# A change to a kernel

A Trainium2 kernel in raw Bass. Each change is traced through the code before it is run; then its result is given, and at the end why.

## The inputs

From the reference program:

~~~python
D_MODEL = 1024
BATCH = 1
SEQ = 512
DEPTH = 1
DEC_BATCH = 8
DEC_SEQ = 4
PAST_LEN = 4096
PAGE_SIZE = 128
W_MIX = 512
N_BRANCH = 4
RG_BLOCKS = 8
RG_BLOCK = W_MIX // RG_BLOCKS
RG_CONV = 4
RG_C = 8.0
CONF_CONV = 31
POOL_WINDOWS = (2, 4, 8, 16)
POOL_GROUPS = len(POOL_WINDOWS)
POOL_GW = W_MIX // POOL_GROUPS
POOL_BUF = max(POOL_WINDOWS) - 1
SC_CONV = 3
D_FF = -(-8 * D_MODEL // (3 * 256)) * 256
IN_COLS = 8 * W_MIX + N_BRANCH * D_MODEL
ALPHA = (2 * DEPTH) ** 0.25
BETA = (8 * DEPTH) ** -0.25
LN_EPS = 1e-5
kernel_name = "hybrid_rglru_conformer_pool_shortconv_decode_step"
~~~

The reference program's inputs, by name, type and shape:

~~~text
x_prompt: float32 [1, 512, 1024]
x_sample: float32 [8, 4, 1024]
state_rglru_h: float32 [1, 8, 512]
state_rglru_conv: float32 [1, 8, 3, 512]
state_conformer_conv: float32 [1, 8, 30, 512]
state_pool: float32 [1, 8, 15, 512]
state_shortconv: float32 [1, 8, 2, 512]
w_in: float32 [1, 1024, 8192]
rg_conv_w: float32 [1, 4, 512]
rg_conv_b: float32 [1, 512]
rg_w_a: float32 [1, 8, 64, 64]
rg_b_a: float32 [1, 512]
rg_w_x: float32 [1, 8, 64, 64]
rg_b_x: float32 [1, 512]
rg_lambda: float32 [1, 512]
cf_conv_w: float32 [1, 31, 512]
cf_conv_b: float32 [1, 512]
cf_ln_g: float32 [1, 512]
cf_ln_b: float32 [1, 512]
pool_w: float32 [1, 4, 128, 128]
pool_scale: float32 [1, 512]
sc_conv_w: float32 [1, 3, 512]
w_branch: float32 [1, 4, 512, 1024]
w_out: float32 [1, 1024, 1024]
ln1_g: float32 [1, 1024]
ln1_b: float32 [1, 1024]
w_ff_gate: float32 [1, 1024, 2816]
w_ff_up: float32 [1, 1024, 2816]
w_ff_down: float32 [1, 2816, 1024]
ln2_g: float32 [1, 1024]
ln2_b: float32 [1, 1024]
~~~

## The kernel

This version passes the check below. Parts that the changes do not touch are left out, as marked.

~~~python
from contextlib import ExitStack
import concourse.bass as bass
from concourse import mybir
F32 = mybir.dt.float32
F32R = mybir.dt.float32r
ALU = mybir.AluOpType
ACT = mybir.ActivationFunctionType
ds = bass.ds
P = 128
D = 1024
W = 512
SEQ = 512
B, T = 8, 4
NT = SEQ + B * T
HALF = NT // 2
FF = 2816
KD, KW, KF = D // P, W // P, FF // P
RING = 4
# ... lines 19 to 21 left out
A_X, A_GATE, B_VAL, B_GATE, C_IN, D_B, D_C, D_H = range(8)
IN_ORDER = (B_VAL, B_GATE, D_C, D_H, D_B, C_IN, A_X, A_GATE)
GATE_COL = 8 * W
BRANCH_ORDER = (3, 2, 0, 1)
U_MIX = KW * 8
# ... lines 27 to 34 stand in the diff
U_END = U_DOWN + 3 * KD
T_FF = U_OUT // 2
T_DOWN = T_FF + 2
M_CONV, M_SC, M_H = 0, B * (RG_TAPS - 1), B * (RG_TAPS - 1) + B * (SC_TAPS - 1)
V_RGW = M_H + B
# ... lines 40 to 46 left out
class Chain:
# ... lines 48 to 56 left out
    def enter(self, i, per):
        self.start += self.local if isinstance(self.base, int) else 0
        self.base, self.local, self.per = i * per + self.start, 0, per
    def leave(self, count):
        assert self.local == self.per, (self.local, self.per)
        self.start += self.per * count
        self.base, self.local = self.start, 0
# ... lines 64 to 66 left out
def build(nc, i_, o_):
    with ExitStack() as ctx:
        def sem(name):
            return ctx.enter_context(nc.semaphore(name))
        CH = NT * 4
        base = (nc.sbuf_base + 63) // 64 * 64
        top = [base]
        def take(nbytes):
            at = top[0]
            top[0] += (nbytes + 31) // 32 * 32
            assert top[0] <= nc.sbuf_usable_end, (name_of[0], top[0], nc.sbuf_usable_end)
            return at
        name_of = [""]
        def at(name, shape, dt, offset):
            name_of[0] = name
            return nc.alloc_sbuf_tensor_at(name, shape, dt, offset=offset)
# ... lines 83 to 93 left out
        at_f = take(KD * CH)
        at_s = take(4 * CH)
# ... lines 96 to 99 left out
        confT = new("confT", [P, KW, B * 30], F32)
        poolT = new("poolT", [P, KW, B * POOL_BUF], F32)
# ... lines 102 to 107 left out
        h_last = new("h_last", [P, KW, 1 + B], F32)
        at_r = top[0]
        merged = at("merged", [P, KD, NT], F32, at_f)
        S = [at(f"scr{j}", [P, NT], F32, at_s + j * CH) for j in range(4)]
# ... lines 112 to 117 left out
        at_sig = take(2 * CH)
        at_u = take(5 * CH)
        at_st = at_u + 4 * 400
# ... lines 121 to 123 left out
        sig = [at(f"sig{j}", [P, NT], F32, at_sig + j * CH) for j in range(2)]
        sq_th = at("sq_th", [P, KW, NT], F32, at_u)
        pool_t = at("pool_t", [P, KW, NT], F32, at_u)
        bsq = at("bsq", [P, KW, NT], F32, at_s)
        at_sm = at_r + 6 * KW * CH + 3 * KW * CH
        b_std = at("b_std", [P, NT], F32, at_v)
        b_mean = at("b_mean", [P, NT], F32, at_u + 4 * CH)
        b_tmp = at("b_tmp", [P, NT], F32, at_s + 2 * CH)
        assert CH <= 4 * KW * B * 30
        packed = at("packed", [P, 400], F32, at_u)
        GS = KD // 2 * HALF * 4
        at_xc = at_r + 6 * KW * CH
        prod = at("prod", [P, NT], F32, at_sm + 2 * GS)
        g_kept_1, g_kept_2, g_kept_5 = (at(n, [P, HALF], F32, o) for n, o in (
            ("g_kept_1", at_sm + 2 * GS + CH), ("g_kept_2", at_v + GS), ("g_kept_5", at_xc + GS)))
        assert 2 * GS + CH + HALF * 4 <= 2 * 12 * P * 4 and GS + HALF * 4 <= 4 * KW * B * (30 + POOL_BUF)
        xm_hi = at("xm_hi", [P, KD, NT], F32R, at_r + 4 * KW * CH)
        xm_lo = at("xm_lo", [P, KD, NT], F32R, at_r + 7 * KW * CH)
        g_sum_hi = [at(f"g_sum_hi{j}", [P, KD // 2, HALF], F32R, at_r + j * GS) for j in range(4)]
        g_sum_lo = [at(f"g_sum_lo{j}", [P, KD // 2, HALF], F32R, o)
                    for j, o in enumerate((at_sm, at_sm + GS, at_v, at_xc))]
        made_at = ((at_f + 4 * CH, at_f + 6 * CH),) * 2 + ((at_u, at_u + 2 * CH),) * 2
        g_made = [at(f"g_made{j}", [P, KD // 2, HALF], F32, made_at[j][0]) for j in range(4)]
        g_made_lo = [at(f"g_made_lo{j}", [P, KD // 2, HALF], F32R, made_at[j][0]) for j in range(4)]
        g_made_hi = [at(f"g_made_hi{j}", [P, KD // 2, HALF], F32R, made_at[j][1]) for j in range(4)]
# ... lines 149 to 164 stand in the diff
        rsq0, rsq1, acc_r, acc_q, mean_h, tmp_h = (
            at(n, [P, HALF], F32, at_s + j * HALF * 4) for j, n in enumerate(
                ("rsq0", "rsq1", "acc_r", "acc_q", "mean_h", "tmp_h")))
        rsq = (rsq0, rsq1)
        hid = at("hid", [P, KF, NT], F32, at_r + KF * CH)
        h_lo = at("h_lo", [P, KF, NT], F32R, at_r + KF * CH)
        h_hi_a = at("h_hi_a", [P, KD, NT], F32R, at_f)
        h_hi_b = at("h_hi_b", [P, KF - KD, NT], F32R, at_r)
        assert at_r + 2 * KF * CH <= nc.sbuf_usable_end
# ... lines 174 to 176 left out
        at_k = at_r + (KF - KD) * CH
        r_tok = at("r_tok", [P, NTILE, D], F32, at_k)
        assert at_k + 4 * NTILE * D <= at_r + KF * CH
        at_t = at_r + 2 * KF * CH
        rs_tok = at("rs_tok", [B * T, D], F32, at_t)
        g_row = at("g_row", [P, D], F32, at_t + 4 * D)
        b_row = at("b_row", [P, D], F32, at_v)
        assert 4 * D <= 4 * KW * B * (30 + POOL_BUF) and at_t + 8 * D <= nc.sbuf_usable_end
        KH = KD // 2
# ... lines 186 to 192 left out
        assert at_r + 2 * SB + 6 * WB <= at_r + KF * CH
# ... lines 194 to 197 left out
        up_1, up_2, gate_1, gate_2, kept_1, kept_2, kept_5 = (
            at(n, [P, HALF], F32, at_s + j * HALF * 4) for j, n in enumerate(
                ("up_1", "up_2", "gate_1", "gate_2", "kept_1", "kept_2", "kept_5")))
        def nth(q, d, per=1):
            return q * per + d if isinstance(q, int) else q[0] * (2 * per) + (q[1] * per + d)
        def has(q, back):
            return not isinstance(q, int) or q >= back
        def landed(q):
            half = q // 2 if isinstance(q, int) else q[0] + q[1] // 2
            return half * 16 + 16 * (LANDED_Q + 1)
        def hidden(q):
            return q + 2 if isinstance(q, int) else q[0] * 2 + (q[1] + 2)
        x_tok = at("x_tok", [P, SEQ // P, D], F32, at_y)
        at_i = at_y + SEQ // P * D * 4
        xs_tok = at("xs_tok", [B * T, D], F32, at_i)
        misc_tok = at("misc_tok", [M_ROWS, W], F32, at_i + 4 * D)
        conf_tok = at("conf_tok", [120, 2, W], F32, at_i + 4 * D + 4 * W)
        pool_tok = at("pool_tok", [120, W], F32, at_i + 4 * D + 12 * W)
        ln_tok = at("ln_tok", [32, P], F32, at_i + 4 * D + 16 * W)
        sm_raw = at("sm_raw", [P, 12, P], F32, at_i + 4 * D + 16 * W + 4 * P)
        assert at_i + 4 * D + 16 * W + 4 * P + 48 * P <= at_y + 6 * KW * CH
        PAD_A, PAD_B, PAD_C, PAD_D = RG_TAPS - 1, CF_TAPS - 1, POOL_BUF, SC_TAPS - 1
        t2 = [at_f]
        def pad(name, n, dt=F32):
            off = t2[0]
            t2[0] += (4 * n + 31) // 32 * 32
            assert t2[0] <= at_s + 4 * CH, name
            return at(name, [P, n], dt, off)
        def padded(w):
            return w + SEQ + B * (w + T)
# ... lines 228 to 235 left out
        assert at_st + 4 * 9 * P + 4 * padded(PAD_C) <= at_u + 5 * CH
# ... lines 237 to 244 left out
            return aux[:, 2 * s:2 * s + 2, 0:HALF]
        g_ps = main[:, 0:2, :].rearrange("p a n -> p (a n)")
        b_ps = aux[:, 2:4, :].rearrange("p a n -> p (a n)")
        LAST = ((2, NTILE + 1, 2 * P, NT), (0, 2, 0, 2 * P))
        SPLIT = SEQ // 2
# ... lines 250 to 256 stand in the diff
            return ap.rearrange("p (h n) -> p h n", h=2)
        def steps(ap):
            return ap.rearrange("p (b t) -> p b t", b=B)
        def pr(buf, w, first, n=SEQ):
            return buf[:, first:first + n]
        def sa(buf, w, first, n=T, b0=0, b1=B):
            return steps(buf[:, w + SEQ:w + SEQ + B * (w + T)])[:, b0:b1, first:first + n]
# ... lines 264 to 275 left out
        w_hi_ready, w_lo_ready = sem("w_hi_ready"), sem("w_lo_ready")
        unit_done = sem("unit_done")
        tile_out = [sem("tile_out0"), sem("tile_out1")]
# ... lines 279 to 282 left out
        dve = sem("dve_steps")
# ... lines 284 to 290 left out
        ya_ready, yb_ready = sem("ya_ready"), sem("yb_ready")
# ... lines 292 to 318 left out
        gt1_ready, gt2_ready, gt3_ready, gt4_ready, gt_hi_ready, gt_lo_ready = map(
            sem, ("gt1_ready", "gt2_ready", "gt3_ready", "gt4_ready", "gt_hi_ready", "gt_lo_ready"))
# ... lines 321 to 346 left out
        def _(sp):
            nc.disable_value_cache = True
            def unit(u, s, src):
                if not (isinstance(u, int) and u < RING):
                    sp.wait_ge(w_lo_ready, u - (RING - 1))
                sp.dma_start(raw[s][:, 0:src.shape[1], :], src).then_inc(raw_landed[s], 16)
            def in_col(idx, c):
                return w_in[:, :, ds(IN_ORDER[idx] * W + c * P, P)]
            sp.dma_start(xs_tok[:, :], x_s).then_inc(x_landed[4], 16)
            unit(0, 0, in_col(0, 0))
            for j in range(SEQ // P):
                sp.dma_start(x_tok[:, j, :], x_p[:, j, :]).then_inc(x_landed[j], 16)
            for idx in range(1, RING - 1):
                unit(idx, idx, in_col(idx, 0))
            small = ((misc_tok[M_CONV:M_SC, :], rows3(i_["state_rglru_conv"])),
# ... lines 362 to 376 left out
                     (pool_tok[:, :], rows3(i_["state_pool"]))) + tuple(
                         (ln_tok[8 * j:8 * j + 8, :], i_[n].rearrange("a (k p) -> (a k) p", p=P))
                         for j, n in enumerate(("ln1_g", "ln1_b", "ln2_g", "ln2_b")))
            assert len(small) == N_SMALL
            for dst, src in small:
                sp.dma_start(dst, src).then_inc(small_landed, 16)
            unit(RING - 1, RING - 1, in_col(RING - 1, 0))
            sp.wait_ge(sm_zeroed, 1)
            for k0, name in ((0, "rg_w_a"), (KW, "rg_w_x")):
                w = i_[name].rearrange("a (c two) i j -> (a two) i c j", two=2)
                for two in range(2):
                    q = slice(64 * two, 64 * two + 64)
                    sp.dma_start(sm_raw[q, k0:k0 + KW, q], w[two]).then_inc(sm_landed, 16)
            sp.dma_start(sm_raw[:, 2 * KW:3 * KW, :],
                         i_["pool_w"].rearrange("a g i j -> i (a g) j")).then_inc(sm_landed, 16)
            with sp.Fori(1, KW - 1 + 1) as c_1:
# ... lines 393 to 403 left out
            def spill(j, part):
                ready, src = ((g_hi_ready, g_made_hi), (g_lo_ready, g_made_lo))[part]
                sp.wait_ge(ready, j + 1)
                sp.dma_start(kept_sums[2 * j + part], src[j][:, :, :].bitcast(F32)).then_inc(spilled[j], 16)
            def bring_back(j, part):
                if part == 0:
                    sp.wait_ge(unit_done, U_MIX + 16)
                elif j < 2:
                    sp.wait_ge(side_done, 3 * KW)
# ... lines 413 to 423 stand in the diff
                if k == 11:
                    spill(0, 0)
                    spill(0, 1)
                elif k == 13:
# ... lines 428 to 434 left out
                    spill(3, 0)
                    spill(3, 1)
                elif 21 <= k <= 24:
                    bring_back(k - 21, 0)
# ... lines 439 to 445 stand in the diff
                        sp.wait_ge(gt4_ready, g)
                    unit(u + mm, mm, gate_cols(n, i, mm))
                if g == 0:
                    bring_back(3, 1)
                for mm in range(2):
                    unit(u + 2 + mm, 2 + mm, branch_cols(n, i, 1 - mm))
            sp.wait_ge(h_copied, 1)
            sp.dma_start(rows2(o_["prompt_h"]), h_rows[0:1, :]).then_inc(stored, 16)
            sp.dma_start(rows2(o_["sample_h"]), h_rows[1:1 + B, :]).then_inc(stored, 16)
            sp.wait_ge(gt4_ready, GATE_QUADS)
            with sp.Fori(1, KD // RING + 1) as i_1:
# ... lines 457 to 462 left out
            for q in range(2):
                sp.wait_ge(w_lo_ready, U_FF + 2 * q + 2)
                for j, w in enumerate((w_g, w_u)):
                    sp.dma_start(raw[2 * q + j][:, :, :], w[:, :, (q + 2) * P:(q + 3) * P])\
                      .then_inc(raw_landed[2 * q + j], 16)
            with sp.Fori(1, QUADS // 2) as i:
                for p in range(2):
                    sp.wait_ge(right_lo_ready, i * 2 + (p - 1))
                    for j, w in enumerate((w_g, w_u)):
                        sp.dma_start(raw[2 * p + j][:, :, :], w[:, :, ds(i * (2 * P) + (p + 2) * P, P)])\
                          .then_inc(raw_landed[2 * p + j], 16)
            for m in range(KD):
                k = 0
                for part, n in enumerate(DOWN_SPLIT):
                    j = 3 * m + part
                    if j < RING:
                        sp.wait_ge(right_lo_ready, QUADS - 1 + j // 2)
                    if j == 2 * RING:
                        sp.wait_ge(stored, 2 * 16)
                        sp.wait_ge(p4_done, QUADS)
                        for dst, name in ((g_row, "ln2_g"), (b_row, "ln2_b")):
                            sp.dma_start(dst[:, :], i_[name].to_broadcast([P, D])).then_inc(row_vecs, 16)
                    unit(U_DOWN + j, j % RING, w_d[:, k:k + n, m * P:m * P + P])
                    k += n
            for rdy, cnt, dst, src in (
# ... lines 488 to 493 left out
                sp.wait_ge(rdy, cnt)
                sp.dma_start(dst, src).then_inc(stored, 16)
            sp.wait_ge(stored, 16 * 9)
            sp.wait_ge(tails_stored, 1 + 9 * 16 * KW)
            nc.disable_value_cache = False
        @block.gpsimd
        def _(pool):
# ... lines 501 to 517 left out
            def lo(u, s, n):
                pool.wait_ge(w_hi_ready, u + 1)
                pool.tensor_tensor(w_lo[s][:, 0:n, :], raw[s][:, 0:n, :], w_hi[s][:, 0:n, :].bitcast(F32),
                                   ALU.subtract).then_inc(w_lo_ready, 1)
            for u in range(RING):
                lo(u, u, 8)
# ... lines 524 to 556 left out
            for c in range(KW):
                for j in range(8):
                    u = RING + 8 * c + j
                    lo(u, u % RING, 8 if u < U_MIX else (8, KW)[u % 2])
# ... lines 561 to 573 left out
            for u in range(RING):
                lo(U_MIX + RING + u, u, (8, KW)[u % 2])
            pool.wait_ge(bsq_ready, 1)
            after(link(pool.tensor_tensor(bsq[:, 0, :], bsq[:, 0, :], bsq[:, 1, :], ALU.add)))
            link(pool.tensor_tensor(bsq[:, 0, :], bsq[:, 0, :], bsq[:, 2, :], ALU.add))
            after(link(pool.tensor_tensor(bsq[:, 1, :], bconv[:, 0, :], bconv[:, 1, :], ALU.add)))
            link(pool.tensor_tensor(bsq[:, 0, :], bsq[:, 0, :], bsq[:, 3, :], ALU.add))
            after(link(pool.tensor_tensor(bsq[:, 1, :], bsq[:, 1, :], bconv[:, 2, :], ALU.add)))
            pool.tensor_tensor(bsq[:, 1, :], bsq[:, 1, :], bconv[:, 3, :], ALU.add).then_inc(bsq_summed, 1)
# ... lines 583 to 588 stand in the diff
                pool.tensor_tensor(dst[:, :, :], raw[s][:, :, :], src_hi[:, :, :].bitcast(F32),
                                   ALU.subtract).then_inc(w_lo_ready, 1)
            def x1_lo(h, k):
                cols = slice(h * HALF, (h + 1) * HALF)
                pool.wait_ge(x1_hi_ready, h * KD + k + 1)
                pool.tensor_tensor(x_lo[:, k, cols], merged[:, k, cols], x_hi[:, k, cols].bitcast(F32),
                                   ALU.subtract).then_inc(x1_lo_ready, 1)
            for u in range(RING):
                lo(U_OUT + u, u, 8)
            for m in range(RING):
                lo_to(U_OUT + RING + m, wx_lo[m], wx_hi[m], m)
            lo(U_FF, 0, 8)
            lo(U_FF + 1, 1, 8)
            for k in range(KD):
                x1_lo(0, k)
                if k % 4 == 3:
                    lo(U_FF + 2 + k // 4, 2 + k // 4, 8)
            for k in range(KD):
                x1_lo(1, k)
            with pool.Fori(0, KD // 4) as i:
                for j in range(12):
                    lo(i * 12 + (U_DOWN + j), j % RING, DOWN_SPLIT[j % 3])
            pool.wait_ge(row_vecs, 32)
            for n, (j, cols) in enumerate(((3, slice(0, D)), (2, slice(D // 2, D)), (1, slice(D // 2, D)))):
# ... lines 613 to 618 left out
        def _(act):
            def hi(u, s):
                count = (u // RING) * 16 + 16 if isinstance(u, int) else u_quot(u, s)
                if isinstance(u, int) and u >= U_DOWN:
# ... lines 623 to 715 left out
            with act.Fori(0, KW - 1) as c:
# ... lines 717 to 751 left out
            def gt_high(g, j):
                act.wait_ge((gt1_ready, gt2_ready, gt4_ready)[j], g + 1)
                if not (isinstance(g, int) and g == 0):
                    act.wait_ge((gp5_done, gp6_done, gp4_done)[j], g)
                act.activation(gt_hi[j][:, :, :], gt[j][:, :, :], ACT.Copy).then_inc(gt_hi_ready, 1)
# ... lines 757 to 761 left out
            def branch_high(i):
                act.wait_ge(bsig_ready, i + 1)
                act.activation(Y_C[:, i, :], bconv[:, i, :], ACT.Copy).then_inc(byhi_ready, 1)
            def gate_quad(q, i, last=False):
                u, g = i * 4 + (U_MIX + 16 * q), quad_of(q, i)
                first = isinstance(g, int) and g == 0
                def keep(done, kept, bank, out, free):
                    act.wait_ge(done, g + 1)
                    if not first:
                        act.wait_ge(free, g)
                    act.activation(kept[:, :], main[:, bank, 0:HALF], ACT.Copy).then_inc(out, 1)
# ... lines 773 to 778 stand in the diff
                used(u, 0)
                act.wait_ge(gc11_ready, g + 1)
                act.activation(sig[0][:, 0:HALF], sig[0][:, 0:HALF], ACT.Sigmoid)
                if not last:
                    act.wait_ge(gt3_ready, g + 2)
                used(u + 1, 1)
                act.wait_ge(gc22_ready, g + 1)
                act.activation(sig[1][:, :], sig[1][:, :], ACT.Sigmoid).then_inc(tile_out[0], 1)
                if q == 2:
                    branch_high(i)
                used(u + 2, 2)
                act.wait_ge(gp4_done, g + 1)
                act.activation(sig[0][:, HALF:NT], main[:, 0, 0:HALF], ACT.Sigmoid).then_inc(tile_out[0], 1)
# ... lines 792 to 798 stand in the diff
                gate(u, 0, 0)
                if jobs:
# ... lines 801 to 807 stand in the diff
                used(u + 1, 1)
                if jobs:
                    side(4 * (i - 1) + 1)
                if tails:
                    store_tails(KW - 1)
# ... lines 813 to 824 stand in the diff
                if jobs:
                    side(4 * (i - 1) + 2)
                used(u + 3, 3)
                if jobs:
                    side(4 * (i - 1) + 3)
            act.wait_ge(lam_ready, 1)
            act.activation(spv[:, 1, :], spv[:, 0, :], ACT.Exp).then_inc(z_ready, 1)
            pairs(0, 0, tails=True)
            act.wait_ge(tile_out[1], U_MIX // 2 + 2)
# ... lines 834 to 836 left out
            for i in range(1, KD // 2):
                pairs(0, i, jobs=True)
            act.wait_ge(th_ready, KW)
            for j in (2, 3):
                act.wait_ge(spilled[j], 2 * 16)
# ... lines 842 to 851 stand in the diff
            with act.Fori(0, 3) as i:
                gate_quad(3, i)
            gate_quad(3, 3, last=True)
            def square(h, m):
                act.wait_ge(r_ready, h * KD + m + 1)
# ... lines 857 to 982 left out
            with act.Fori(1, QUADS // 2 - 1) as i:
# ... lines 984 to 1012 left out
            def rows(m):
# ... lines 1014 to 1016 left out
                act.activation(rs_tok[:, m * P:m * P + P], aux[0:B * T, 2 + m % 2, 0:P], ACT.Copy)\
# ... lines 1018 to 1032 left out
            for n, (j0, j1, c0, c1) in enumerate(LAST):
# ... lines 1034 to 1036 left out
                if n == 0:
                    ins = act.activation(rs_tok[:, D - P:D], aux[0:B * T, 1, 2 * P:3 * P], ACT.Copy)
# ... lines 1039 to 1047 left out
        def _(pe):
            def passes(ps, pairs, last):
                n = len(pairs)
                for k, (wh, wl, xh, xl) in enumerate(pairs):
                    for j, (w, x) in enumerate(((wl, xh), (wh, xl), (wh, xh))):
# ... lines 1053 to 1056 left out
            def unit(u, s, xs, ps_slot, first=True, last=True, n0=0, ready=None):
                pe.wait_ge(w_lo_ready, u + 1)
                n = len(xs)
                for k, (xh, xl) in enumerate(xs):
                    if ready:
                        pe.wait_ge(ready, n0 + k + 1)
                    for j, (w, x) in enumerate(((w_lo, xh), (w_hi, xl), (w_hi, xh))):
                        for h in range(2):
                            ps = slot(ps_slot) if isinstance(ps_slot, int) else ps_slot
                            mm = pe.matmul(ps[:, h, :], w[s][:, k, :],
                                           x[:, h * HALF:(h + 1) * HALF],
                                           start=(first and k == 0 and j == 0),
# ... lines 1069 to 1088 left out
            def first_unit(h, chunks):
                bank, cols = ((main[:, 0, 0:SPLIT], slice(0, SPLIT)),
                              (main[:, 1, 0:NT - SPLIT], slice(SPLIT, NT)))[h]
                for k in chunks:
                    pe.wait_ge(x_lo_ready, 4 * h + k // 2 + 2)
                    for t, (w, x) in enumerate(((w_lo, x_hi), (w_hi, x_lo), (w_hi, x_hi))):
# ... lines 1095 to 1103 left out
            pe.wait_ge(w_lo_ready, 1)
# ... lines 1105 to 1126 left out
            def turn_tails(c):
                pe.wait_ge(ax_used, c + 2)
                pe.wait_ge(tails_out, c + 1)
                for j, (buf, w) in enumerate(((ax_pad, PAD_A), (glu_pad, PAD_B), (cin_pad, PAD_C),
# ... lines 1131 to 1137 left out
            with pe.Fori(0, KW - 1) as c:
# ... lines 1139 to 1170 left out
            def pairs(q, i, xs, branch_ready, tails=False, jobs=False):
                for mm_ in range(2):
                    u = i * 4 + (U_MIX + 16 * q + 2 * mm_)
                    t2_ = i * 2 + ((U_MIX + 16 * q) // 2 + mm_ + 1)
                    pe.wait_ge(tile_out[0], t2_)
                    unit(u, 2 * mm_, x_in, 0)
                    early = q == 0 and i == 2 and mm_ == 0
                    if early:
                        b_sums()
                    elif jobs:
                        side(4 * (i - 1) + 2 * mm_)
                    pe.wait_ge(tile_out[1], t2_)
                    pe.wait_ge(branch_ready, KW)
                    unit(u + 1, 2 * mm_ + 1, xs, 1)
                    if tails and mm_ == 0:
                        turn_tails(KW - 1)
                    if early:
                        side(4 * (i - 1) + 2 * mm_)
                    if jobs:
                        side(4 * (i - 1) + 2 * mm_ + 1)
# ... lines 1191 to 1193 left out
            def multiply(bank, hi_w, lo_w, k0, xs, first=False):
                for k, (xh, xl) in enumerate(xs):
                    for j, (w, x) in enumerate(((lo_w, xh), (hi_w, xl), (hi_w, xh))):
                        mm = pe.matmul(bank, w[:, k0 + k, :], x, start=(first and k == 0 and j == 0),
                                       stop=(k == KH - 1 and j == 2), skip_group_check=not first)
                return mm
            def gate_quad(q, i, xs, branch_ready):
                u, g = i * 4 + (U_MIX + 16 * q), quad_of(q, i)
                t2_ = i * 2 + ((U_MIX + 16 * q) // 2 + 1)
                first = isinstance(g, int) and g == 0
                bank_a, bank_b, bank_c = main[:, 0, 0:HALF], aux[:, 1, 0:HALF], main[:, 1, 0:HALF]
                left, right = (w_hi[0], w_lo[0]), (w_hi[1], w_lo[1])
                sums_ = [(gt_hi[j], gt_lo[j]) for j in range(3)]
                def sum_g(j):
                    if first:
                        pe.wait_ge(sums_back, 8 * 16)
                    return [(g_sum_hi[j][:, k, :], g_sum_lo[j][:, k, :]) for k in range(KH)]
                pe.wait_ge(w_lo_ready, u + 1)
                pe.wait_ge(tile_out[0], t2_)
                multiply(bank_a, *left, 0, block_x(0, 0), first=True).then_inc(gp1_done, 1)
                pe.wait_ge(gt_lo_ready, g * 3 + 1)
                multiply(bank_c, *sums_[0], 0, sum_g(0), first=True).then_inc(gp5_done, 1)
                pe.wait_ge(gt_lo_ready, g * 3 + 2)
                pe.wait_ge(g_kept_1_ready, g + 1)
                multiply(bank_a, *sums_[1], 0, sum_g(1)).then_inc(gp6_done, 1)
                multiply(bank_b, *left, KH, block_x(KH, 0), first=True).then_inc(unit_done, 1)
                pe.wait_ge(w_lo_ready, u + 2)
                pe.wait_ge(g_kept_5_ready, g + 1)
                multiply(bank_c, *right, KH, sum_g(2)).then_inc(gp3_done, 1)
                pe.wait_ge(g_kept_2_ready, g + 1)
                multiply(bank_a, *right, 0, sum_g(3)).then_inc(unit_done, 1)
                pe.wait_ge(tile_out[1], t2_)
                pe.wait_ge(branch_ready, KW)
                unit(u + 2, 2, xs, 1)
                pe.wait_ge(gt_lo_ready, g * 3 + 3)
                pe.wait_ge(gc22_ready, g + 1)
                multiply(bank_a, *sums_[2], 0, block_x(KH, 1)).then_inc(gp4_done, 1)
                unit(u + 3, 3, xs, aslot(1))
            for q in range(4):
                yq = (Y_D, Y_C, Y_A, Y_C)[q]
                xs = [(yq[:, k, :], yq[:, KW + k, :]) for k in range(KW)]
                if q == 3:
                    for c in range(KW):
                        mm = pe.transpose(aux[0:1 + B, 0, c * P:c * P + P], h_last[:, c, :], ident[:, :])
                    mm.then_inc(h_turned, 1)
                branch_ready = (yd_ready, yc_split, ya_ready, yb_ready)[q]
                if q == 0:
                    for i in range(KD // 2):
                        pairs(0, i, xs, branch_ready, tails=(i == 0), jobs=(i > 0))
                    continue
                if q == 1:
# ... lines 1245 to 1253 stand in the diff
                        gate_quad(q, i, xs, branch_ready)
            def half_unit(hi_w, lo_w, xs, bank, h, ready=None, n0=0, first=True, last=True, k0=0):
                cols = slice(h * HALF, (h + 1) * HALF)
                for k, (xh, xl) in enumerate(xs, k0):
                    if ready:
                        pe.wait_ge(ready, n0 + k + 1)
                    for j, (w, x) in enumerate(((lo_w, xh), (hi_w, xl), (hi_w, xh))):
                        mm = pe.matmul(bank, w[:, k, :], x[:, cols], start=(first and k == k0 and j == 0),
                                       stop=(last and k == k0 + len(xs) - 1 and j == 2))
# ... lines 1263 to 1274 left out
            xs = [(xm_hi[:, k, :], xm_lo[:, k, :]) for k in range(KD)]
            for slot_ in range(2):
                pe.wait_ge(tile_out[slot_], U_OUT // 2 + 1 - slot_)
            for h in range(2):
                for m in range(KD):
# ... lines 1280 to 1282 left out
                    if h == 0:
                        pe.wait_ge(w_lo_ready, U_OUT + m + 1)
                    w = (w_hi[m], w_lo[m]) if m < RING else (wx_hi[m - RING], wx_lo[m - RING])
                    if step < RING:
                        if step == 2:
                            pe.wait_ge(tile_out[1], U_OUT // 2 + 1)
                        half_unit(*w, xs[:KD - 2], main[:, step, 0:HALF], 0,
                                  ready=merged_ready if step == 0 else None, last=False)
                        if step == RING - 1:
                            pe.wait_ge(merged_ready, KD)
                            for j in range(RING):
                                half_unit(w_hi[j], w_lo[j], xs[KD - 2:], main[:, j, 0:HALF], 0,
                                          first=False, k0=KD - 2).then_inc(half_done, 1)
                        continue
                    half_unit(*w, xs, main[:, step % 4, 0:HALF], h)\
# ... lines 1298 to 1302 left out
            for j in range(4):
                pe.wait_ge(w_lo_ready, U_FF + j + 1)
# ... lines 1305 to 1308 left out
                if j == 0:
                    half_unit(w_hi[j], w_lo[j], x_in[:KH], ff_bank(j, 0), 0, ready=x1_lo_ready, last=False)
                    sums(1)
                    half_unit(w_hi[j], w_lo[j], x_in[KH:], ff_bank(j, 0), 0, ready=x1_lo_ready,
                              first=False, k0=KH)
# ... lines 1314 to 1316 left out
            for k in range(KD):
                pe.wait_ge(x1_lo_ready, KD + k + 1)
                for j in range(2):
                    mm = half_unit(w_hi[j], w_lo[j], x_in[k:k + 1], ff_bank(j, 1), 1, first=(k == 0),
# ... lines 1321 to 1332 left out
            def quad(q, p, before):
# ... lines 1334 to 1341 left out
                multiply(bank_a, *left, 0, block_x(0, 1), first=True).then_inc(p1_done, 1)
# ... lines 1343 to 1348 left out
                multiply(bank_c, *sums_[0], 0, sum_x(0), first=True).then_inc(p5_done, 1)
# ... lines 1350 to 1360 left out
                multiply(bank_b, *left, KH, block_x(KH, 1), first=True).then_inc(p2_done, 1)
# ... lines 1362 to 1370 left out
            with pe.Fori(1, QUADS // 2 - 1) as i:
# ... lines 1372 to 1374 left out
            def turn_rows(m):
# ... lines 1376 to 1381 left out
                pe.transpose(aux[0:B * T, 2 + m % 2, 0:P], r[:, SEQ:NT], ident[:, :]).then_inc(rows_turned, 1)
            pe.wait_ge(tile_out[1], T_DOWN + 1)
            for m in range(KD - 1):
# ... lines 1385 to 1391 left out
                for part, n in enumerate(DOWN_SPLIT):
                    u = U_DOWN + 3 * m + part
                    unit(u, u % RING, [(h_hi(k + j), h_lo[:, k + j, :]) for j in range(n)],
                         down_slot(m), first=(part == 0), last=(part == 2), n0=k,
# ... lines 1396 to 1401 left out
            def turn_last(n):
# ... lines 1403 to 1407 left out
                if n == 0:
                    mm = pe.transpose(aux[0:B * T, 1, 2 * P:3 * P], S[1][:, SEQ:NT], ident[:, :])
                mm.then_inc(rows_turned, 1)
            pe.wait_ge(tile_out[1], T_DOWN + (KD - 1) // 2 + 1)
            for n, (j0, j1, c0, c1) in enumerate(LAST):
                k = 0
                for part, parts_ in enumerate(DOWN_SPLIT):
                    u = U_END - 3 + part
                    if n == 0:
                        pe.wait_ge(w_lo_ready, u + 1)
                    w_h, w_l = w_hi[u % RING], w_lo[u % RING]
                    for i in range(parts_):
# ... lines 1420 to 1424 left out
                        for t, (w, x) in enumerate(((w_l, xh), (w_h, xl), (w_h, xh))):
# ... lines 1426 to 1431 left out
        def _(ve):
            ch = Chain(ve, dve)
            link, after = ch.link, ch.after
# ... lines 1435 to 1492 left out
            def every(buf, w, taps):
                first = buf[:, w + SEQ:w + SEQ + B * (w + T)]
                return bass.AP(first.tensor, first.offset, [first.ap[0], [w + T, B], [1, T], [1, taps]])
            def per_tap(c, first, taps):
                v = miscT[:, c, first:first + taps]
                return bass.AP(v.tensor, v.offset, [v.ap[0], [0, B], [0, T], [1, taps]])
            by_tap = aux[:, 2:4, :].rearrange("p a n -> p (a n)")[:, 0:B * T * CF_TAPS]\
                .rearrange("p (b t k) -> p b t k", b=B, t=T)
# ... lines 1501 to 1521 left out
            for c in range(KW):
# ... lines 1523 to 1532 left out
                first = CONF_TAPS_0 if c == 0 else CONF_TAPS_1
                conformer_taps(c, range(0, first), taps_done)
# ... lines 1535 to 1547 left out
                conformer_taps(c, range(first, CONF_TAPS_2), taps_done)
# ... lines 1549 to 1557 left out
                after(ch.base + ch.local)
# ... lines 1559 to 1574 left out
            ch.flush()
            def product(q, i, mm, quad=False):
                u = i * 4 + (U_MIX + 16 * q)
                ve.wait_ge(tile_out[0], i * 2 + ((U_MIX + 16 * q) // 2 + (1 - mm if quad else mm) + 2))
                ve.wait_ge(unit_done, u + ((4 - mm) if quad else (2 * mm + 2)))
                m = i * 2 + mm
                ps = aslot(1) if quad and not mm else slot(1)
                if q == 0:
                    ve.tensor_tensor(halves(merged[:, m, :]), slot(1), halves(sig[mm][:, :]), ALU.mult)\
                      .then_inc(tile_out[1], 1)
                    return
                ve.tensor_tensor(halves(prod[:, :]), ps, halves(sig[mm][:, :]), ALU.mult)\
                  .then_inc(tile_out[1], 1)
                ve.wait_ge(tile_out[1], i * 2 + ((U_MIX + 16 * q) // 2 + (1 - mm if quad else mm) + 2))
                v = link(ve.tensor_tensor(merged[:, m, :], merged[:, m, :], prod[:, :], ALU.add))
                after(v)
                if q == 3:
                    split(merged[:, m, :], xm_hi[:, m, :], xm_lo[:, m, :]).then_inc(merged_ready, 1)
            def decay_start(c):
                s_d = S[0]
                ve.wait_ge(th_ready, c + 1)
                after(link(ve.tensor_scalar(s_d[:, :], th[:, c, :], 1.0, None, ALU.add)))
                after(link(ve.reciprocal(s_d[:, :], s_d[:, :])))
            def decay_and_input(c):
                s_d, s_a, s_b, s_x = S
                link(ve.tensor_scalar(s_a[:, :], s_d[:, :], 2.0, -1.0, ALU.mult, ALU.add))
                link(ve.tensor_tensor(s_b[:, :], sq_th[:, c, :], s_d[:, :], ALU.mult))
                after(link(ve.scalar_tensor_tensor(s_x[:, :], igate[:, c, :], 2.0, xc[:, c, :],
                                                   ALU.mult, ALU.mult)))
                after(link(ve.tensor_tensor(s_b[:, :], s_b[:, :], s_x[:, :], ALU.mult)))
            def recurrence(c):
                s_d, s_a, s_b, s_x = S
                a0 = steps(s_a[:, SEQ:NT])[:, :, 0:1].rearrange("p b o -> p (b o)")
                b0 = steps(s_b[:, SEQ:NT])[:, :, 0:1].rearrange("p b o -> p (b o)")
                after(link(ve.tensor_tensor(s_x[:, 0:B], a0, miscT[:, c, M_H:M_H + B], ALU.mult)))
                link(ve.tensor_tensor(b0, b0, s_x[:, 0:B], ALU.add))
                after(link(ve.tensor_scalar(a0, a0, 0.0, None, ALU.mult)))
                after(link(ve.tensor_tensor_scan(s_x[:, :], s_a[:, :], s_b[:, :], 0.0, ALU.mult, ALU.add)))
                link(ve.tensor_copy(h_last[:, c, 0:1], s_x[:, SEQ - 1:SEQ]))
                link(ve.tensor_copy(h_last[:, c, 1:1 + B],
                                    steps(s_x[:, SEQ:NT])[:, :, T - 1:T].rearrange("p b o -> p (b o)")))
                after(link(ve.tensor_tensor(s_b[:, :], s_x[:, :], agate[:, c, :], ALU.mult)))
                after(link(ve.tensor_scalar(Y_A[:, c, :], s_b[:, :], 1.0, None, ALU.mult)))
                ve.tensor_tensor(Y_A[:, c + KW, :], s_b[:, :], Y_A[:, c, :].bitcast(F32), ALU.subtract)\
                    .then_inc(ya_ready, 1)
                ve.wait_ge(ya_ready, c + 1)
            def statistics(n, mean, var, prod2, sem_out):
                ve.wait_ge(b_summed, 1)
                link(ve.tensor_scalar(halves(mean[:, :]), aslot(0), 1.0 / n, None, ALU.mult))
                after(ch.base + ch.local)
# ... lines 1625 to 1662 left out
            product(0, 0, 0)
            g_sum(0)
            product(0, 0, 1)
            softplus()
            g_low(0)
            product(0, 1, 0)
            g_sum(1)
            product(0, 1, 1)
# ... lines 1671 to 1677 left out
            statistics(W, b_mean, b_std, b_tmp, bvar_ready)
            ve.wait_ge(spilled[1], 2 * 16)
            product(0, 2, 0)
# ... lines 1681 to 1684 left out
            product(0, 2, 1)
# ... lines 1686 to 1688 left out
            product(0, 3, 0)
# ... lines 1690 to 1692 left out
            product(0, 3, 1)
            decay_start(0)
            gb11, gb21 = raw[0][:, 0:KH_, :], raw[0][:, KH_:KD, :]
            gb12, gb22 = raw[1][:, 0:KH_, :], raw[1][:, KH_:KD, :]
            def gt_two(g, u):
                for s_ in range(2):
                    ve.wait_ge(raw_landed[s_], u * 4 + 16)
                if not (isinstance(g, int) and g == 0):
# ... lines 1701 to 1703 left out
            def gt_third(g):
                ve.wait_ge(gt1_ready, g + 1)
                if not (isinstance(g, int) and g == 0):
                    ve.wait_ge(gp6_done, g)
                ve.tensor_tensor(gt[1][:, :, :], gb22, gt[0][:, :, :], ALU.subtract).then_inc(gt2_ready, 1)
            def gt_fourth(g):
                ve.wait_ge(gt2_ready, g + 1)
                if not (isinstance(g, int) and g == 0):
# ... lines 1712 to 1717 left out
            def branch_out(i):
                ve.wait_ge(byhi_ready, i + 1)
                ve.tensor_tensor(Y_C[:, i + KW, :], bconv[:, i, :], Y_C[:, i, :].bitcast(F32), ALU.subtract)\
                  .then_inc(yb_ready, 1)
            def w_low(u, s, n):
                ve.wait_ge(w_hi_ready, u + 1)
                ve.tensor_tensor(w_lo[s][:, 0:n, :], raw[s][:, 0:n, :], w_hi[s][:, 0:n, :].bitcast(F32),
# ... lines 1725 to 1731 stand in the diff
                    gt_fourth(g + 1)
                    gt_low(g + 1, 0)
                ve.wait_ge(unit_done, u + 1)
                ve.wait_ge(g_kept_1_ready, g + 1)
                ve.wait_ge(tile_out[1], i * 2 + ((U_MIX + 16 * q) // 2 + 1))
                ve.tensor_tensor(sig[0][:, 0:HALF], aux[:, 1, 0:HALF], g_kept_1[:, :], ALU.add)\
                  .then_inc(gc11_ready, 1)
                if not last:
                    gt_low(g + 1, 1)
                ve.wait_ge(gp3_done, g + 1)
                ve.wait_ge(g_kept_2_ready, g + 1)
                ve.tensor_tensor(sig[1][:, 0:HALF], main[:, 1, 0:HALF], g_kept_2[:, :], ALU.add)\
                  .then_inc(gc12_ready, 1)
                if not last:
                    w_low(u + 4, 0, 8)
                ve.wait_ge(unit_done, u + 2)
                ve.wait_ge(g_kept_5_ready, g + 1)
                ve.tensor_tensor(sig[1][:, HALF:NT], main[:, 0, 0:HALF], g_kept_5[:, :], ALU.add)\
                  .then_inc(gc22_ready, 1)
                if not last:
                    w_low(u + 5, 1, 8)
                if q == 2:
                    branch_out(i)
                if not last:
                    w_low(u + 6, 2, KW)
                product(q, i, 1, quad=True)
                if not last:
                    gt_low(g + 1, 2)
                product(q, i, 0, quad=True)
            def second_quarter(i):
                ve.wait_ge(gelu_ready, 1)
                if isinstance(i, int):
                    ve.wait_ge(sqrt_ready, 1)
                else:
                    ve.wait_ge(sqrt_ready, 2)
                    decay_start(i)
                decay_and_input(i)
                product(1, i, 0)
                recurrence(i)
# ... lines 1771 to 1794 stand in the diff
                ch.enter(i, 4)
                gate_quad(3, i)
            ch.leave(3)
            gate_quad(3, 3, last=True)
            ch.flush()
# ... lines 1800 to 1906 left out
            ch.flush()
# ... lines 1908 to 1987 left out
            with ve.Fori(1, QUADS // 2 - 1) as i:
# ... lines 1989 to 2014 left out
            def row_statistics(m):
# ... lines 2016 to 2018 left out
                link(ve.bn_stats(bn[0:B * T, NTILE, m, :], rs_tok[:, m * P:m * P + P]))
# ... lines 2020 to 2034 left out
            def last_statistics(h, j0, j1):
                ve.wait_ge(rows_out, KD + h)
                for j in range(j0, j1):
                    q = P if j < NTILE else B * T
                    t = r_tok[:, j, D - P:D] if j < NTILE else rs_tok[:, D - P:D]
                    link(ve.bn_stats(bn[0:q, j, KD - 1, :], t))
                after(ch.base + ch.local)
                for j in range(j0, j1):
                    q = P if j < NTILE else B * T
# ... lines 2044 to 2064 left out
            finish(rs_tok[:, :], B * T, NTILE, slice(0, D))
# ... lines 2066 to 2077 left out
_OUTS = [("y_prompt", (1, SEQ, D)), ("y_sample", (B, T, D)),
         ("prompt_h", (1, 1, W)), ("prompt_rgc", (1, 1, 3, W)), ("prompt_cf", (1, 1, 30, W)),
         ("prompt_pool", (1, 1, 15, W)), ("prompt_sc", (1, 1, 2, W)),
         ("sample_h", (1, B, W)), ("sample_rgc", (1, B, 3, W)), ("sample_cf", (1, B, 30, W)),
         ("sample_pool", (1, B, 15, W)), ("sample_sc", (1, B, 2, W))]
# ... lines 2083 to 2097 left out
~~~

## The check

Each version is built for the chip and then run in the instruction-level simulator with its race detector on. The run must end, and the outputs must be finite and agree with the reference within bounds. A version can fail by a data race, a semaphore race, a deadlock, NaN or inf, wrong values, a read of memory that it has not written, or a refusal by the build. The simulator fills memory that was never written with NaN and refuses most reads of bytes that still belong to an earlier tile.

## Change 1, to the kernel above

~~~diff
--- before.py
+++ after.py
@@ -27,8 +27,8 @@
 U_OUT = U_MIX + 4 * 2 * KD
 U_FF = U_OUT + KD
 QUADS = KF - 2
-GATE_QUADS = 7
-U_QUAD = U_MIX + 36
+GATE_QUADS = 8
+U_QUAD = U_MIX + 32
 U_DOWN = U_FF + 4
 LANDED_Q = U_FF // RING + 1
 DOWN_SPLIT = (8, 8, KF - 16)
@@ -149,16 +149,16 @@
         kept_sums = nc.dram_tensor("kept_sums", [8, P, KD // 2, HALF], F32, kind="Internal").ap()
         GB = KD // 2 * P * 4
         gt = [at(f"gt{j}", [P, KD // 2, P], F32, o)
-              for j, o in enumerate((at_u, at_u + GB, at_s + 2 * GB))]
+              for j, o in enumerate((at_u, at_u + GB, at_u + 4 * CH))]
         gt_lo = [at(f"gt_lo{j}", [P, KD // 2, P], F32R, at_u + j * GB) for j in range(3)]
         gt_hi = [at(f"gt_hi{j}", [P, KD // 2, P], F32R, o)
                  for j, o in enumerate((at_u + 3 * GB, at_s, at_s + GB))]
-        assert 4 * GB <= 4 * CH and 3 * GB <= 4 * CH and GS == 2 * CH
+        assert 4 * GB <= 4 * CH and 2 * GB <= 2 * CH and GS == 2 * CH
         Y_D, Y_C, Y_A = y
         at_y = at_r
         th = at("th", [P, KW, NT], F32, at_y + 4 * KW * CH)
         igate = at("igate", [P, KW, NT], F32, at_y + 5 * KW * CH)
-        h_rows = at("h_rows", [1 + B, W], F32, at_u + 4 * CH)
+        h_rows = at("h_rows", [1 + B, W], F32, at_s + 2 * CH)
         wx_hi = [at(f"wx_hi{s}", [P, 8, P], F32R, at_r + 2 * KW * CH + 4096 * s) for s in range(RING)]
         wx_lo = [at(f"wx_lo{s}", [P, 8, P], F32R, at_r + 4096 * s) for s in range(RING)]
         assert RING * 4096 <= 2 * KW * CH
@@ -250,7 +250,7 @@
         def turned_rows(h, b):
             return (main, aux)[h][:, b, :].rearrange("p (k n) -> p k n", k=2)
         def quad_of(q, i):
-            return i + (4 * q - 9)
+            return i + (4 * q - 8)
         def down_slot(m):
             return aslot(1) if m == 0 else slot(m % 2)
         def halves(ap):
@@ -413,11 +413,11 @@
                 elif j == 2:
                     sp.wait_ge(bnorm_ready, KW)
                 else:
-                    sp.wait_ge(ya_ready, KW)
+                    sp.wait_ge(tile_out[1], KD - 2 + (U_MIX + 16) // 2 + 2)
                 sp.wait_ge(spilled[j], 2 * 16)
                 sp.dma_start((g_sum_hi, g_sum_lo)[part][j][:, :, :].bitcast(F32), kept_sums[2 * j + part])\
                   .then_inc(sums_back, 16)
-            for k in range(36):
+            for k in range(32):
                 q, i, mm = k // 16, k % 16 // 4, k % 4 // 2
                 cols = (gate_cols, branch_cols)[k % 2](BRANCH_ORDER[q], i, mm)
                 unit(U_MIX + k, k % RING, cols)
@@ -439,7 +439,7 @@
                 elif 25 <= k <= 27:
                     bring_back(k - 25, 1)
             for g in range(GATE_QUADS):
-                q, i, u = 2 + (g + 1) // 4, (g + 1) % 4, U_QUAD + 4 * g
+                q, i, u = 2 + g // 4, g % 4, U_QUAD + 4 * g
                 n = BRANCH_ORDER[q]
                 for mm in range(2):
                     if g and mm == 0:
@@ -583,6 +583,8 @@
             with pool.Fori(2, (U_QUAD - U_MIX) // RING) as i:
                 for u in range(RING):
                     lo(i * RING + (U_MIX + u), u, (8, KW)[u % 2])
+            for u in range(RING):
+                lo(U_QUAD + u, u, (8, KW)[u // 2])
             pool.wait_ge(w_lo_ready, U_OUT)
             def lo_to(u, dst, src_hi, s):
                 pool.wait_ge(w_hi_ready, u + 1)
@@ -773,6 +775,9 @@
                 keep(gp1_done, g_kept_1, 0, g_kept_1_ready, gc11_ready)
                 keep(gp5_done, g_kept_5, 1, g_kept_5_ready, gc22_ready)
                 keep(gp6_done, g_kept_2, 0, g_kept_2_ready, gc12_ready)
+                if first:
+                    act.wait_ge(ya_ready, KW)
+                    gt_high(0, 2)
                 if not last:
                     gt_high(g + 1, 0)
                     gt_high(g + 1, 1)
@@ -792,7 +797,7 @@
                 if not last:
                     gt_high(g + 1, 2)
                 used(u + 3, 3)
-            def pairs(q, i, tails=False, jobs=False):
+            def pairs(q, i, tails=False, jobs=False, first_sums=False):
                 u = i * 4 + (U_MIX + 16 * q)
                 if tails:
                     pack_tails(KW - 1)
@@ -801,7 +806,7 @@
                     side(4 * (i - 1))
                 if q == 0 and i == 3:
                     g_high(3)
-                if q == 2:
+                if first_sums:
                     for j in range(2):
                         gt_high(0, j)
                     act.wait_ge(gt3_ready, 1)
@@ -813,12 +818,9 @@
                 if q == 0 and i == 2:
                     act.wait_ge(bvar_ready, 1)
                     act.activation(b_std[:, :], b_std[:, :], ACT.Sqrt).then_inc(bstd_ready, 1)
-                if q == 1 and isinstance(i, int):
+                if q == 1 and isinstance(i, int) and i == 0:
                     for c in range(KW):
                         branch_gate(c)
-                if q == 2:
-                    gt_high(0, 2)
-                    branch_high(0)
                 gate(u + 2, 2, 1)
                 if q == 0 and i < 3:
                     g_high(i)
@@ -842,10 +844,10 @@
             for c0, c1 in ((0, 1), (1, KW)):
                 act.activation(sq_th[:, c0:c1, :], th[:, c0:c1, :], ACT.Sqrt, bias=1e-30).then_inc(sqrt_ready, 1)
             pairs(1, 0)
-            with act.Fori(1, KD // 2) as i:
+            with act.Fori(1, KD // 2 - 1) as i:
                 pairs(1, i)
-            pairs(2, 0)
-            for i in range(1, KD // 2):
+            pairs(1, KD // 2 - 1, first_sums=True)
+            for i in range(KD // 2):
                 gate_quad(2, i)
             act.wait_ge(h_turned, 1)
             act.activation(h_rows[:, :], aux[0:1 + B, 0, :], ACT.Copy).then_inc(h_copied, 1)
@@ -1245,9 +1247,8 @@
                     with pe.Fori(0, KD // 2) as i:
                         pairs(q, i, xs, branch_ready)
                 if q == 2:
-                    pairs(q, 0, xs, branch_ready)
-                    gate_quad(q, 1, xs, branch_ready)
-                    with pe.Fori(2, KD // 2) as i:
+                    gate_quad(q, 0, xs, branch_ready)
+                    with pe.Fori(1, KD // 2) as i:
                         gate_quad(q, i, xs, branch_ready)
                 if q == 3:
                     with pe.Fori(0, 4) as i:
@@ -1725,7 +1726,10 @@
                                  ALU.subtract).then_inc(w_lo_ready, 1)
             def gate_quad(q, i, last=False):
                 u, g = i * 4 + (U_MIX + 16 * q), quad_of(q, i)
-                w_low(u + 3, 3, KW)
+                if isinstance(g, int) and g == 0:
+                    ve.wait_ge(w_lo_ready, u + 4)
+                else:
+                    w_low(u + 3, 3, KW)
                 if not last:
                     gt_two(g + 1, u + 4)
                     gt_third(g + 1)
@@ -1771,24 +1775,23 @@
                 product(1, i, 1)
             second_quarter(0)
             ch.flush()
-            with ve.Fori(1, KD // 2) as i:
+            with ve.Fori(1, KD // 2 - 1) as i:
                 ch.enter(i - 1, 2 + PER_REC)
                 second_quarter(i)
-            ch.leave(KD // 2 - 1)
+            ch.leave(KD // 2 - 2)
+            last_i = KD // 2 - 1
+            decay_start(last_i)
+            decay_and_input(last_i)
             gt_two(0, U_QUAD)
             gt_third(0)
             gt_fourth(0)
-            product(2, 0, 0)
+            product(1, last_i, 0)
             gt_low(0, 0)
             gt_low(0, 1)
-            ve.wait_ge(w_lo_ready, U_QUAD)
-            w_low(U_QUAD, 0, 8)
-            w_low(U_QUAD + 1, 1, 8)
+            recurrence(last_i)
+            product(1, last_i, 1)
             gt_low(0, 2)
-            branch_out(0)
-            w_low(U_QUAD + 2, 2, KW)
-            product(2, 0, 1)
-            for i in range(1, KD // 2):
+            for i in range(KD // 2):
                 gate_quad(2, i)
             ch.flush()
             with ve.Fori(0, 3) as i:
~~~

### Trace

1. The hunks, in order.
- `GATE_QUADS` goes 7→8 and `U_QUAD` goes `U_MIX + 36`→`U_MIX + 32`.
- `gt[2]` moves from `at_s + 2 * GB` to `at_u + 4 * CH`; `h_rows` moves from `at_u + 4 * CH` to `at_s + 2 * CH`; an assert changes.
- `quad_of` offset goes 9→8.
- SP: `bring_back(3, 1)` waits on `tile_out[1]` instead of `ya_ready`; the unit loop runs 32 trips; the g-to-(q, i) map changes.
- Pool: four more `lo` calls for `U_QUAD..U_QUAD+3`.
- ACT: `gt_high(0, 2)` goes into the first quad behind `ya_ready`; `first_sums` replaces `q == 2`; `branch_gate` is limited to i == 0; loops are re-cut.
- PE: `gate_quad(2, 0)` replaces `pairs(2, 0)`.
- DVE: the first quad waits for `w_lo_ready`; the last second-quarter trip is peeled around the gt work.

2. Numbers: U_MIX = 4*8 = 32, U_QUAD = 64, U_OUT = 96, CH = 544*4 = 2176, GB = 2048, HALF*4 = 1088. `quad_of(2,0)` = 0, `quad_of(2,3)` = 3, `quad_of(3,0)` = 4, `quad_of(3,3)` = 7: eight quads. SP with g = 0 gives q = 2, i = 0, u = 64; g = 7 gives q = 3, i = 3, u = 92, ending at 95. The counts agree.

3. Does `gt[2]` fit? It spans at_u+8704 to 10752, and `at_u = take(5 * CH)` is 10880 bytes. `gt_hi[0]` spans 6144 to 8192. `sq_th` ends at 8704. No overlap with `gt[2]`. `b_mean` shares its place; its readers are left out, but `bnorm_ready` belongs to q = 0 and 1 work, well before.

4. Do gt writes hit live scratch? DVE runs `decay_start(3)`, `decay_and_input(3)`, then `gt_two(0, 64)`. The last decay step is wrapped in `after(link(...))`, so the reads of `sq_th` and S[0] have finished. `gt_hi[1]` is at_s+0..2048, inside S[0], and `gt_high(0,1)` waits `gt2_ready`; `recurrence` uses only S[1..3]. `gt_hi[2]` is at_s+2048..4096 and touches S[1], which `recurrence(3)` reads; `act.wait_ge(ya_ready, KW)` precedes it, and that count comes at the end of the recurrence. Closed.

5. Weights: Pool's `Fori(2, 8)` ends at unit 63; then `lo(64..67)` with sizes 8, 8, KW, KW, matching two gate units and two branch units. DVE at g = 0 waits `w_lo_ready` ≥ 68, then runs `w_low` of 68 and on, so the two incrementing engines follow one another. For g ≥ 1, `w_low(u + 3, 3, KW)` completes each quad. Pool next waits `w_lo_ready` ≥ 96. No semaphore race.

6. Can `bring_back(3, 1)` stall? It needs `tile_out[1]` ≥ 6 + 24 + 2 = 32. `product(1, 3, 0)` itself waits for 3*2 + 24 + 0 + 2 = 32 after its own increment, so that is the count it makes. It follows `decay_and_input(3)`, the last read of `xc`, which `g_sum_lo[3]` overwrites. Before it DVE needs raw units 64 and 65, which SP issues before the bring-back. No cycle.

7. Can the first quad stall? PE gp1 waits `tile_out[0]` ≥ 33 and w_lo 65; gp5 and gp6 need `gt_lo_ready` 1 and 2 and `sums_back` 128. DVE posts both gt_lo values before `recurrence(3)`. ACT copies banks, then waits `ya_ready` ≥ 4, then `gt_high(0,2)`; DVE's `gt_low(0,2)` comes after recurrence and `product(1,3,1)`. PE's third gt wait is after gp3. Every wait has an earlier producer.

8. PSUM: main banks 0 and 1 are taken after `tile_out[0]` ≥ 33, that is, after ACT read the last q = 1 gate; slot(1) after `tile_out[1]` ≥ 33. Y_C is overwritten by `branch_high(0)` only after a quad signal from PE, which finishes its matmuls in program order, so q = 1's reads are over. `branch_out` runs 4 times, giving yb_ready = 4 = KW. `branch_gate` still runs only in `pairs(1, 0)`. `leave(2)` matches `Fori(1, 3)`.

9. `h_rows`: now at_s+4352..6400, partitions 0 to 8. Is its write safe? ACT writes it after `h_turned`, behind `gate_quad(2, 3)`; S[2] is dead once `ya_ready` is 4, and `gt_hi[2]` ends at 4096. Closed on that side.

10. Who overwrites it after the copy? The lists at at_s place `mean_h` at 4*1088 = 4352..5440, `tmp_h` at 5440..6528 and `kept_1` at 4352..5440. All three are work buffers of the phases after the gate quads and cover partitions 0 to 8. The readers of `h_rows` are the SP DMAs `sp.dma_start(rows2(o_["prompt_h"]), h_rows[0:1, :]).then_inc(stored, 16)` and its sample twin.

11. What orders those DMA reads before the new writes? Their completion signal is `stored`. SP then issues `sp.wait_ge(gt4_ready, GATE_QUADS)` and further loads without waiting for it. The printed waits are `sp.wait_ge(stored, 2 * 16)` at j == 2*RING, in the down projection, and the final one. The Trainium skill's DMA page says that completion is not FIFO per issuing engine and that the full count on the semaphore is the ordering available.

12. Was that wait enough before? At at_u + 4*CH the later tenant suggested by the wait's position is `g_row`, loaded right behind it. The new place is rewritten earlier: `mean_h` and `tmp_h` in the first normalisation, `kept_1` in the feed-forward quads, both before j = 8 of the down units. The diff adds no `stored` wait for those writers. Their own lines are left out, so a hidden one cannot be excluded, but the old placement gave no visible reason for it.

13. Forecast: the arithmetic, weight order, gt scratch and progress of the re-cut quads hold. The unresolved access is the DMA read of `h_rows` against the later overwrite of at_s+4352..6400, with no printed wait between them. A race report there is likeliest, with a pass as the alternative if an unprinted wait covers it.

Verdict before the run: it fails with a data race (chance of passing: 42 in 100).

### Result

The version passed the check.

## Why change 1 passed

A near version failed with a data race:

~~~text
RaceCondition: Single-core race (core 0)
WRITE(gt_hi2_134) without proper synchronization with prior op READ(scr1_77) which is DVE instruction #394, but this WRITE is only synchronized with DVE instructions through #390.
Prior Instruction I-8004 : DVE TensorScalarPtr wait:S[dve_steps]>=314 out=[dt.float32@scr3_79_set:[[544, 128], [1, 544]]] in=[dt.float32@scr1_77_set:[[544, 128], [1, 544]], 0, dt.float32@scr2_78_set:[[544, 128], [1, 544]]] op0=AluOpType.mult reverse0=False op1=AluOpType.add reverse1=False apply_transpose=False is_tensor_scalar_addr=False is_scalar_tensor_tensor=True is_tensor_tensor_scan=True negate_second_output=False  update:S[dve_steps]++1
[cut]
~~~

From that version to this one:

~~~diff
--- before.py
+++ after.py
@@ -777,4 +777,5 @@
                 keep(gp6_done, g_kept_2, 0, g_kept_2_ready, gc12_ready)
                 if first:
+                    act.wait_ge(ya_ready, KW)
                     gt_high(0, 2)
                 if not last:
~~~

The tightest place is `gt_high(0, 2)`. It writes `gt_hi[2]` at `at_s + GB`, bytes 2048 to 4096 of the `at_s` region, while `S[1]` (`scr1`) spans 2176 to 4352.

The change moves the first quad's `gt` work on DVE ahead of `recurrence(last_i)`, whose `tensor_tensor_scan` reads `s_a`, that is `scr1`. The waits ACT already had are met too early: `gt_high` waits `gt4_ready`, which goes with `gt_fourth(0)`, and the `keep` calls reach back only to `gt_low(0, 0)` and `gt_low(0, 1)`. All of these DVE calls precede the recurrence.

`act.wait_ge(ya_ready, KW)` closes the gap: the fourth `ya_ready` increment is on the last subtract of `recurrence(3)`, after the scan through `after(link(...))`.

The near version lacks only that line. Its message names WRITE `gt_hi2` against READ `scr1` by DVE #394, a scan writing `scr3`, with ACT synchronised only through #390.

In the kernel before the change, `second_quarter` ran all four recurrences before `gt_two(0, U_QUAD)`, so the `gt` signals themselves came after the scans.

The deciding rule, from the message and the code: here ACT's write must be ordered behind a DVE signal at or after the last read of the shared bytes.

On a chip. No chip run of this version is shown, and a pass in the simulator leaves that open.

The trace in hindsight. Step 4 found the true risk and closed it with the right line. The forecast went wrong in steps 10 to 13, which ranked `h_rows` above it. Steps 11 to 13 treated the absence of a printed `stored` wait before `mean_h`, `tmp_h` and `kept_1` as a likely race. That was assumed: no unordered pair was ever shown. The run reports no race there. Which line orders those accesses is not shown.

Step 12 also took `g_row`, from the position of the wait alone, as the later tenant of `at_u + 4 * CH`. The printed line is `g_row = at("g_row", [P, D], F32, at_t + 4 * D)`, with `at_t = at_r + 2 * KF * CH`, and the lines that would fix `at_u` against `at_r` are left out, so the printed code neither shows nor excludes an overlap. The suggestion that the wait at `j == 2 * RING` is what protected the old place was therefore a guess.

The other counts, 33, 32, 68 and 128 among them, hold on recount.

To carry over. When a change moves one engine's staging work ahead of a computation whose scratch shares bytes with another engine's output, check that the writer waits on a signal issued after the last read of that scratch, not only on the moved work's signal.
